# Transformer layer: stick-breaking attention, cross-attention and convolutional gated feed-forward network

A Trainium2 kernel in Tile, and a series of changes to it. Each change is traced through the code, then its result is given.

The kernel keeps nearly every matmul operand as a high and a low float32r part made by `split`, and `mm3` adds three partial products into one PSUM accumulation. Sixteen stick-breaking heads run while generators feed in the projections of later heads and the memory projections. After that come an output projection with layer norm, four cross-attention heads, a second projection with layer norm, and a gated convolutional feed-forward whose up and down projections use seven block products in place of eight. Weights pass through the two-slot tags `wraw` and `whl`, intermediates go through DRAM tiles, and pools are opened and closed on both sides of SBUF as the phases change. Semaphores generated from tile accesses order the engines, and a slot is written again only when every access to its earlier tile has finished.

## The inputs

The reference program's inputs, by name, type and shape:

~~~text
x: float32 [1, 1024, 1024]
mem: float32 [1, 256, 1024]
ln_g: float32 [1, 3, 1024]
ln_b: float32 [1, 3, 1024]
mix_wo: float32 [1, 1024, 1024]
sb_win: float32 [1, 1024, 3072]
fox_win: float32 [0, 1024, 3088]
fox_bf: float32 [0, 16]
ml_win: float32 [0, 1024, 3080]
ml_bi: float32 [0, 4]
ml_bf: float32 [0, 4]
gla_win: float32 [0, 1024, 3088]
gla_wa2: float32 [0, 16, 512]
gla_ba: float32 [0, 512]
gla_norm_g: float32 [0, 256]
xa_wq: float32 [1, 1024, 1024]
xa_wkv: float32 [1, 1024, 2048]
xa_wo: float32 [1, 1024, 1024]
ffn_up: float32 [1, 1024, 5632]
ffn_conv: float32 [1, 3, 1, 5632]
ffn_conv_b: float32 [1, 5632]
ffn_down: float32 [1, 2816, 1024]
~~~

## The kernel

This version passes the check below.

~~~python
from contextlib import ExitStack
import numpy as np
import concourse.bass as bass
import concourse.tile as tile
import concourse.bacc as bacc
from concourse import mybir
from concourse.bass_utils import run_bass_kernel_spmd
from concourse.masks import make_identity
F32 = mybir.dt.float32
R = mybir.dt.float32r
AF = mybir.ActivationFunctionType
ALU = mybir.AluOpType
AX = mybir.AxisListType
PSUM = bass.MemoryType.PSUM
DRAM = bass.MemoryType.DRAM
P = 128
D = 1024
T = 1024
KT = D // P
NTB = T // P
H = 16
M = 256
XH = 4
NFF = 22
ALPHA = 2.0 ** 0.25
EPS = 1e-5
def trunk(ctx, tc, out, xT, xn, memT, wqk, wv, wo, xq, xk, xv, xo, up, cw, dn, lng, lnb):
    nc = tc.nc
    pool = tc.tile_pool
    const = ctx.enter_context(pool(name="const", bufs=1))
    wrawp = ctx.enter_context(pool(name="wraw", bufs=2))
    whlp = ctx.enter_context(pool(name="whl", bufs=2))
    smallp = ctx.enter_context(pool(name="small", bufs=4))
    ps = ctx.enter_context(pool(name="ps", bufs=1, space=PSUM))
    dram = ctx.enter_context(pool(name="dram", bufs=1, space=DRAM))
    ident = const.tile([P, P], F32, name="ident")
    make_identity(nc, ident)
    mhalf = const.tile([P, 1], F32, name="mhalf")
    nc.vector.memset(mhalf, -0.5)
    o_d = [dram.tile([P, KT, P], F32, name=f"o_d{i}") for i in range(NTB)]
    o2_d = [dram.tile([P, KT, P], F32, name=f"o2_d{i}") for i in range(NTB)]
    km_d = [dram.tile([P, M], F32, name=f"km_d{i}") for i in range(KT)]
    vm_d = dram.tile([P, 2, D], F32, name="vm_d")
    h1_d = [dram.tile([P, D], F32, name=f"h1_d{i}") for i in range(NTB)]
    h2_d = [dram.tile([P, D], F32, name=f"h2_d{i}") for i in range(NTB)]
    def acc_tile(shape=(P, 512), name="acc"):
        return ps.tile(list(shape), F32, name=name, tag="acc", bufs=2)
    def pv_tile(shape=(P, 512), name="pv"):
        return ps.tile(list(shape), F32, name=name, tag="pv", bufs=2)
    def z_tile(shape=(P, 512), name="z"):
        return ps.tile(list(shape), F32, name=name, tag="z", bufs=2)
    def tp_tile(shape=(P, 512), name="tp"):
        return ps.tile(list(shape), F32, name=name, tag="tp", bufs=2)
    def split(src, hi, lo, eng_hi="act", eng_lo="dve"):
        if eng_hi == "act":
            nc.scalar.copy(out=hi, in_=src)
        elif eng_hi == "dve":
            nc.vector.tensor_copy(out=hi, in_=src)
        else:
            nc.gpsimd.tensor_scalar(out=hi, in0=src, scalar1=1.0, scalar2=0.0, op0=ALU.mult, op1=ALU.add)
        if eng_lo == "dve":
            nc.vector.tensor_tensor(out=lo, in0=src, in1=hi.bitcast(F32), op=ALU.subtract)
        else:
            nc.gpsimd.tensor_tensor(out=lo, in0=src, in1=hi.bitcast(F32), op=ALU.subtract)
    def load_w(src, eng_hi="pool", eng_lo="pool", dst=None, raw=None):
        if raw is None:
            raw = wrawp.tile([P, 1024], F32, name="wraw")
        nc.sync.dma_start(out=raw, in_=src)
        if dst is None:
            hl = whlp.tile([P, 2, 1024], R, name="whl")
        else:
            hl = dst
        split(raw, hl[:, 0], hl[:, 1], eng_hi, eng_lo)
        return hl
    def mm3(o, lh, ll, rh, rl, first, last):
        nc.tensor.matmul(o, lhsT=lh, rhs=rh, start=first, stop=False)
        nc.tensor.matmul(o, lhsT=lh, rhs=rl, start=False, stop=False)
        nc.tensor.matmul(o, lhsT=ll, rhs=rh, start=False, stop=last)
    xTc = ExitStack()
    xTp = xTc.enter_context(pool(name="xTp", bufs=1, side="right"))
    att_c = ExitStack()
    att = att_c.enter_context(pool(name="att", bufs=1))
    att2 = att_c.enter_context(pool(name="att2", bufs=1))
    att3_c = ExitStack()
    att3 = att3_c.enter_context(pool(name="att3", bufs=1))
    xh = xTp.tile([P, KT, T], R, name="xh")
    xl = xTp.tile([P, KT, T], R, name="xl")
    keep = []
    for i in range(3):
        kb = att.tile([P, T + 1], F32, name=f"keep{i}")
        nc.gpsimd.memset(kb[:, T:T + 1], 1.0)
        keep.append(kb)
    def halves():
        return ((n, slice(512 * n, 512 * n + 512)) for n in range(2))
    def qk_tiles(h):
        return [(att2 if h % 2 else att3).tile([P, T], R, name=f"{n}{h % 2}") for n in ("q1", "q2", "k1")]
    def evacuate(acc, n=512):
        pj = att.tile([P, 512], F32, name="pj", bufs=3)
        nc.scalar.copy(out=pj[:, :n], in_=acc)
        return pj[:, :n]
    def qk_out(qk, acc, ns):
        q1, q2, k1 = qk
        pj = evacuate(acc)
        for dst, r in ((q1, slice(0, 64)), (k1, slice(64, 128))):
            nc.scalar.copy(out=dst[r, ns], in_=pj[r])
        nc.gpsimd.tensor_tensor(out=q1[64:128, ns], in0=pj[0:64], in1=q1[0:64, ns].bitcast(F32), op=ALU.subtract)
        nc.gpsimd.tensor_tensor(out=k1[0:64, ns], in0=pj[64:128], in1=k1[64:128, ns].bitcast(F32), op=ALU.subtract)
        nc.sync.dma_start(out=q2[0:64, ns].bitcast(F32), in_=q1[64:128, ns].bitcast(F32))
        nc.sync.dma_start(out=q2[64:128, ns].bitcast(F32), in_=q1[0:64, ns].bitcast(F32))
    def v_out(vst, acc, n):
        vT = evacuate(acc)
        tp = tp_tile((P, 4, 2, 64), name="tpv")
        for b in range(4):
            nc.tensor.transpose(out=tp[:, b], in_=vT[:, P * b:P * b + P], identity=ident)
        vs = vst[:, 4 * n:4 * n + 4]
        split(tp, vs[:, :, :, 0:64], vs[:, :, :, 64:128])
        nc.gpsimd.tensor_scalar(out=vs[:, :, :, 128:192], in0=vs[:, :, :, 0:64].bitcast(F32),
                                scalar1=1.0, scalar2=0.0, op0=ALU.mult, op1=ALU.add)
    CHUNK = 512
    def proj_part(w, acc, kt, ns):
        mm3(acc, w[:, 0, kt], w[:, 1, kt], xh[:, kt, ns], xl[:, kt, ns], kt == 0, kt == KT - 1)
    def weights(src):
        raw = wrawp.tile([P, 1024], F32, name="wraw")
        nc.sync.dma_start(out=raw, in_=src)
        hl = whlp.tile([P, 2, 1024], R, name="whl")
        for c in range(0, 1024, CHUNK):
            split(raw[:, c:c + CHUNK], hl[:, 0, c:c + CHUNK], hl[:, 1, c:c + CHUNK], "pool", "pool")
        return hl.rearrange("p a (k m) -> p a k m", k=KT)
    def vst_tile(pr):
        return (att2 if pr % 2 else att3).tile([P, KT, 2, 192], R, name=f"vst{pr % 2}")
    heads = {}
    pairs = {}
    ready = {0}
    def proj_steps():
        for h in range(1, H):
            w = weights(wqk[h])
            qk = heads[1] if h == 1 else qk_tiles(h)
            for n, ns in halves():
                acc = acc_tile(name="qkacc")
                for kt in range(KT):
                    proj_part(w, acc, kt, ns)
                    yield
                qk_out(qk, acc, ns)
            heads[h] = qk
            ready.add(h)
            pr = (h + 1) // 2
            if pr < H // 2:
                n = 1 - h % 2
                w = weights(wv[pr])
                if n == 0:
                    pairs[pr] = pairs[1] if pr == 1 else vst_tile(pr)
                acc = acc_tile(name="vtacc")
                for kt in range(KT):
                    proj_part(w, acc, kt, slice(512 * n, 512 * n + 512))
                    yield
                v_out(pairs[pr], acc, n)
    def z_piece(h, i, sig):
        q1, q2, k1 = heads[h]
        tb = slice(P * i, P * i + P)
        S = P * (i + 1)
        off = T - S
        kb = keep[state["units"] % 3]
        state["units"] += 1
        c = S if S <= 512 else 384 if S == 640 else 512
        for (a, b) in reversed([(0, c), (c, S)] if c < S else [(0, S)]):
            z = z_tile()
            nc.tensor.matmul(z[:, :b - a], lhsT=q1[:, tb], rhs=k1[:, a:b], start=True, stop=False)
            nc.tensor.matmul(z[:, :b - a], lhsT=q2[:, tb], rhs=k1[:, a:b], start=False, stop=True)
            nc.scalar.activation(out=kb[:, off + a:off + b], in_=z[:, :b - a], func=AF.Sigmoid, scale=-0.125)
            nc.scalar.activation(out=sig[:, a:b], in_=z[:, :b - a], func=AF.Sigmoid, scale=0.125)
        nc.gpsimd.affine_select(out=kb[:, T - P:T], in_=kb[:, T - P:T], pattern=[[-1, P]], base=-1,
                                channel_multiplier=1, compare_op=ALU.is_ge, fill=1.0)
        nc.gpsimd.affine_select(out=sig[:, S - P:S], in_=sig[:, S - P:S], pattern=[[-1, P]], base=-1,
                                channel_multiplier=1, compare_op=ALU.is_ge, fill=0.0)
        kr = kb[:, off:T][:, ::-1]
        nc.vector.tensor_tensor_scan(out=kr, data0=kr, data1=kr, initial=1.0, op0=ALU.mult, op1=ALU.bypass)
        nc.vector.tensor_tensor(out=sig[:, :S], in0=sig[:, :S], in1=kb[:, off + 1:T + 1], op=ALU.mult)
    def t_piece(sigs, d, b0):
        last = b0 == 2 * d
        slots = [(b0, 0), (b0, 1)] + ([(b0 + 1, 1)] if last else [(b0 + 1, 0), (b0 + 1, 1)])
        wT = att.tile([P, 2, 4, P], R, name="wT", bufs=4)
        tp = tp_tile((P, 4, P))
        for k, (j, u) in enumerate(slots):
            nc.tensor.transpose(out=tp[:, k], in_=sigs[2 * d + u][:, P * j:P * j + P], identity=ident)
        k = len(slots)
        split(tp[:, :k], wT[:, 0, :k], wT[:, 1, :k])
        return wT
    def pv_piece(h, d, b0, wT, pv):
        vst, hh = pairs[h // 2], h % 2
        for j in (b0, b0 + 1):
            last = j == 2 * d + 1
            sl = slice(2, 3) if last else slice(2 * (j - b0), 2 * (j - b0) + 2)
            o = pv[:, int(last):]
            nc.tensor.matmul(o, lhsT=vst[:, j, hh, 0:P], rhs=wT[:, 0, sl], start=j == 0, stop=False)
            nc.tensor.matmul(o, lhsT=vst[:, j, hh, 64:192], rhs=wT[:, 1, sl], start=False, stop=last)
    def o_piece(h, d, pv):
        r = slice(64 * (h % 2), 64 * (h % 2) + 64)
        if h % 2 == 0 and d == 3:
            state["oT"] = att.tile([P, NTB, P], F32, name="oT", bufs=2)
        t1 = att.tile([64, 2, P], F32, name="pv1", bufs=2)
        nc.scalar.copy(out=t1, in_=pv[64:128])
        nc.vector.tensor_tensor(out=state["oT"][r, 2 * d:2 * d + 2], in0=pv[0:64], in1=t1, op=ALU.add)
        if h % 2 == 1:
            for i in (2 * d, 2 * d + 1):
                nc.sync.dma_start(out=o_d[i][:, h // 2], in_=state["oT"][:, i])
    ATT_PE = 0.109 * 36 * 2 + 0.218 * 20
    LEAD = -5
    LAG = 2
    def attention(others):
        seq = [(h, q) for h in range(H) for q in (((3, 0), (2, 1)) if h < H - 1 else ((2, 1), (0, 3)))]
        clock = {"t": 0.0, "n": 0}
        pend = []
        def spend(dt):
            clock["t"] += dt
            if clock["t"] > (H - 1) * ATT_PE:
                return
            while clock["n"] < LEAD + 24 * clock["t"] / ATT_PE:
                clock["n"] += 1
                next(others, None)
        def z_steps(h, quad, sigs):
            while h not in ready:
                next(others)
                clock["n"] += 1
            sig = att.tile([P, 18 * P], F32, name="sig", bufs=2)
            c = 0
            for d in quad:
                for i in (2 * d, 2 * d + 1):
                    sigs[i] = sig[:, c:c + P * (i + 1)]
                    c += P * (i + 1)
                    z_piece(h, i, sigs[i])
                    yield 0.109 * (i + 1)
        def flush():
            h, d, b0, wT, pv = pend.pop(0)
            pv_piece(h, d, b0, wT, pv)
            if b0 == 2 * d:
                o_piece(h, d, pv)
            return 0.436
        def t_steps(h, quad, sigs):
            for d in quad:
                pv = None
                for b0 in range(0, 2 * d + 2, 2):
                    wT = t_piece(sigs, d, b0)
                    yield 0.109 * (4 if b0 < 2 * d else 3)
                    if pv is None:
                        pv = pv_tile((P, 2, P), name="pv")
                    pend.append((h, d, b0, wT, pv))
                    if len(pend) > LAG:
                        yield flush()
        spend(0.0)
        sigs = {}
        for dt in z_steps(*seq[0], sigs):
            spend(dt)
        for g, hq in enumerate(seq):
            nxt = {}
            zs = z_steps(*seq[g + 1], nxt) if g + 1 < len(seq) else iter(())
            tz = tt = 0.0
            for dt in t_steps(*hq, sigs):
                tt += dt
                spend(dt)
                while tz < tt * 18 / 34:
                    dz = next(zs, None)
                    if dz is None:
                        break
                    tz += dz
                    spend(dz)
            for dz in zs:
                spend(dz)
            if seq[min(g + 2, len(seq) - 1)][0] == H - 1:
                state["att3 done"] = True
            sigs = nxt
        while pend:
            spend(flush())
    mem_c = ExitStack()
    wts = []
    def mem_steps():
        mp = mem_c.enter_context(pool(name="memp", bufs=1, side="right", reuse_waits="tile"))
        wop = mem_c.enter_context(pool(name="wop", bufs=1, side="right", reuse_waits="tile"))
        state["rp"] = mem_c.enter_context(pool(name="rp", bufs=2, side="right", reuse_waits="tile"))
        mh = mp.tile([P, KT, M], R, name="mh")
        ml = mp.tile([P, KT, M], R, name="ml")
        for k4 in range(2):
            mraw = wrawp.tile([P, 4, M], F32, name="wraw")
            ks = slice(4 * k4, 4 * k4 + 4)
            nc.sync.dma_start(out=mraw, in_=memT[:, ks])
            split(mraw, mh[:, ks], ml[:, ks], "pool", "pool")
        for n, ns in halves():
            accs = [acc_tile(name="vacc") for m in range(2)]
            for k2 in range(KT // 2):
                w = load_w(xv[n, k2], "pool", "pool", raw=mp.tile([P, 1024], F32, name="xraw", bufs=2)).rearrange("p a (k m) -> p a k m", k=2)
                for k in range(2):
                    kt = 2 * k2 + k
                    for m in range(2):
                        ms = slice(P * m, P * m + P)
                        mm3(accs[m], mh[:, kt, ms], ml[:, kt, ms], w[:, 0, k], w[:, 1, k], kt == 0, kt == KT - 1)
                        yield
            for m in range(2):
                nc.sync.dma_start(out=vm_d[:, m, ns], in_=evacuate(accs[m]))
        for dq in range(KT):
            w = load_w(xk[dq], "pool", "pool", raw=mp.tile([P, 1024], F32, name="xraw", bufs=2)).rearrange("p a (k m) -> p a k m", k=KT)
            wts.append(load_w(wo[dq], "act", "dve", wop.tile([P, 2, D], R, name=f"wo{dq}")))
            acc = acc_tile((P, M), name="kacc")
            for kt in range(KT):
                mm3(acc, w[:, 0, kt], w[:, 1, kt], mh[:, kt], ml[:, kt], kt == 0, kt == KT - 1)
                if kt % 2:
                    yield
            nc.sync.dma_start(out=km_d[dq], in_=evacuate(acc, M))
    def other_steps():
        yield from proj_steps()
        xTc.close()
        while not state["att3 done"]:
            yield
        att3_c.close()
        yield from mem_steps()
    heads[0], heads[1], pairs[0], pairs[1] = qk_tiles(0), qk_tiles(1), vst_tile(0), vst_tile(1)
    w0, wv0 = [], []
    for k2 in range(KT // 2):
        for src, lst in ((wqk[0], w0), (wv[0], wv0)):
            cs = slice(2 * P * k2, 2 * P * k2 + 2 * P)
            if k2 == 0:
                lst += [wrawp.tile([P, 1024], F32, name="wraw"), whlp.tile([P, 2, 1024], R, name="whl")]
            nc.sync.dma_start(out=lst[0][:, cs], in_=src[:, cs])
            split(lst[0][:, cs], lst[1][:, 0, cs], lst[1][:, 1, cs], "pool", "pool")
        for kt in (2 * k2, 2 * k2 + 1):
            xr = att.tile([P, 18 * P], F32, name="sig", bufs=2)
            for n, ns in halves():
                nc.sync.dma_start(out=xr[:, ns], in_=xT[kt, :, ns])
                split(xr[:, ns], xh[:, kt, ns], xl[:, kt, ns])
    w0, wv0 = (w[1].rearrange("p a (k m) -> p a k m", k=KT) for w in (w0, wv0))
    accs = [acc_tile(name="qkacc") for n in range(2)]
    vccs = [pv_tile(name="vtacc") for n in range(2)]
    for kt in range(KT):
        for w, cc in ((w0, accs), (wv0, vccs)):
            for n, ns in halves():
                proj_part(w, cc[n], kt, ns)
    for n, ns in halves():
        qk_out(heads[0], accs[n], ns)
    for n, ns in halves():
        v_out(pairs[0], vccs[n], n)
    state = {"units": 0, "att3 done": False}
    others = other_steps()
    attention(others)
    for _ in others:
        pass
    def load_ln(p, n):
        g = p.tile([P, D], F32, name="lng", bufs=1)
        b = p.tile([P, D], F32, name="lnb", bufs=1)
        nc.sync.dma_start(out=g, in_=lng[n:n + 1].broadcast_to([P, D]))
        nc.sync.dma_start(out=b, in_=lnb[n:n + 1].broadcast_to([P, D]))
        return g, b
    def layer_norm(r, g, b, spread=False):
        st = smallp.tile([P, 2, 6], F32, name="st")
        for c in range(2):
            nc.vector.bn_stats(out=st[:, c], in_=r[:, 512 * c:512 * c + 512])
        mv = smallp.tile([P, 2], F32, name="mv")
        nc.vector.bn_aggr(out=mv, in_=st)
        rs = smallp.tile([P, 1], F32, name="rs")
        nc.vector.tensor_scalar(out=rs, in0=mv[:, 1:2], scalar1=EPS, scalar2=None, op0=ALU.add)
        nc.gpsimd.tensor_tensor(out=rs, in0=rs, in1=mhalf, op=ALU.pow)
        if spread:
            nm = smallp.tile([P, 1], F32, name="nm")
            nc.vector.scalar_tensor_tensor(out=nm, in0=mv[:, 0:1], scalar=-1.0, in1=rs, op0=ALU.mult, op1=ALU.mult)
            nc.scalar.activation(out=r, in_=r, func=AF.Identity, scale=rs, bias=nm)
            nc.gpsimd.tensor_tensor(out=r, in0=r, in1=g, op=ALU.mult)
            nc.vector.tensor_tensor(out=r, in0=r, in1=b, op=ALU.add)
            return
        for c in range(2):
            cs = slice(512 * c, 512 * c + 512)
            nc.vector.scalar_tensor_tensor(out=r[:, cs], in0=r[:, cs], scalar=mv[:, 0:1], in1=g[:, cs],
                                           op0=ALU.subtract, op1=ALU.mult)
            nc.vector.scalar_tensor_tensor(out=r[:, cs], in0=r[:, cs], scalar=rs, in1=b[:, cs],
                                           op0=ALU.mult, op1=ALU.add)
    def out_ln(k, i, src, wts, res, rp, gb, dst_d, evac):
        ob = wrawp.tile([P, KT, P], F32, name="wraw")
        nc.scalar.dma_start(out=ob, in_=src[i])
        obhl = whlp.tile([P, 2, KT, P], R, name="whl")
        split(ob, obhl[:, 0], obhl[:, 1])
        r = rp.tile([P, D], F32, name="r")
        nc.scalar.dma_start(out=r, in_=res[i])
        accs = [(pv_tile if k % 2 else acc_tile)(name="yacc") for n in range(2)]
        for kt in range(KT):
            for n in range(2):
                ns = slice(512 * n, 512 * n + 512)
                mm3(accs[n], obhl[:, 0, kt], obhl[:, 1, kt], wts[kt][:, 0, ns], wts[kt][:, 1, ns],
                    kt == 0, kt == KT - 1)
        for n in range(2):
            ns = slice(512 * n, 512 * n + 512)
            nc.vector.scalar_tensor_tensor(out=r[:, ns], in0=r[:, ns], scalar=ALPHA, in1=accs[n],
                                           op0=ALU.mult, op1=ALU.add)
        layer_norm(r, *gb)
        nc.sync.dma_start(out=dst_d[i], in_=r)
        for c in range(2):
            tp = tp_tile((P, 4, P))
            for b in range(4):
                nc.tensor.transpose(out=tp[:, b], in_=r[:, P * (4 * c + b):P * (4 * c + b) + P], identity=ident)
            evac(i, c, tp)
    att_c.close()
    h1c = ExitStack()
    h1p = h1c.enter_context(pool(name="h1p", bufs=1, reuse_waits="tile"))
    h1h = h1p.tile([P, KT, T], R, name="h1h")
    h1l = h1p.tile([P, KT, T], R, name="h1l")
    def h1_evac(i, c, tp):
        split(tp, h1h[:, 4 * c:4 * c + 4, P * i:P * i + P], h1l[:, 4 * c:4 * c + 4, P * i:P * i + P])
    with ExitStack() as c1:
        lnp = c1.enter_context(pool(name="ln1", bufs=1, side="right", reuse_waits="tile"))
        gb = load_ln(lnp, 0)
        for k, i in enumerate((4, 5, 2, 3, 0, 1, 6, 7)):
            out_ln(k, i, o_d, wts, xn, state["rp"], gb, h1_d, h1_evac)
    mem_c.close()
    wo2c = ExitStack()
    wo2p = wo2c.enter_context(pool(name="wo2p", bufs=1, side="right", reuse_waits="tile"))
    wts2 = [wo2p.tile([P, 2, D], R, name=f"wo2{kt}") for kt in range(KT)]
    with ExitStack() as c2:
        xp = c2.enter_context(pool(name="xp", bufs=2, side="right", reuse_waits="tile"))
        for hd in range(XH):
            kraw = xp.tile([P, 2, M], F32, name="kraw", bufs=1)
            for d in range(2):
                nc.sync.dma_start(out=kraw[:, d], in_=km_d[2 * hd + d])
            vraw = xp.tile([P, 2, M], F32, name="vraw", bufs=1)
            nc.sync.dma_start(out=vraw, in_=vm_d[:, :, M * hd:M * hd + M])
            kh = xp.tile([P, 2, 2, M], R, name="kh", bufs=1)
            vh = xp.tile([P, 2, 2, M], R, name="vh", bufs=1)
            split(kraw, kh[:, 0], kh[:, 1], "pool", "pool")
            split(vraw, vh[:, 0], vh[:, 1], "pool", "pool")
            w = [load_w(xq[2 * hd + d], "pool", "pool").rearrange("p a (k m) -> p a k m", k=KT) for d in range(2)]
            if hd > 0:
                for kt in ((0, 1, 2), (3, 4, 5), (6, 7))[hd - 1]:
                    load_w(xo[kt], "pool", "pool", wts2[kt])
            for th in range(2):
                ts = slice(512 * th, 512 * th + 512)
                q2 = xp.tile([P, 2, 2, 512], R, name="q2T")
                for d in range(2):
                    acc = acc_tile(name="q2acc")
                    for kt in range(KT):
                        mm3(acc, w[d][:, 0, kt], w[d][:, 1, kt], h1h[:, kt, ts], h1l[:, kt, ts],
                            kt == 0, kt == KT - 1)
                    split(acc, q2[:, 0, d], q2[:, 1, d])
                pT = xp.tile([P, 2, 2, 512], R, name="pT")
                for b in range(4):
                    bs = slice(P * b, P * b + P)
                    s = z_tile((P, M), name="sc")
                    for d in range(2):
                        mm3(s, q2[:, 0, d, bs], q2[:, 1, d, bs], kh[:, 0, d], kh[:, 1, d], d == 0, d == 1)
                    nm = smallp.tile([P, 1], F32, name="nm")
                    nc.vector.reduce_max(out=nm, in_=s, axis=AX.X)
                    nc.vector.tensor_scalar(out=nm, in0=nm, scalar1=-1.0 / 16.0, scalar2=None, op0=ALU.mult)
                    p = xp.tile([P, M], F32, name="p", bufs=4)
                    sm = smallp.tile([P, 1], F32, name="sm")
                    nc.scalar.activation(out=p, in_=s, func=AF.Exp, bias=nm, scale=1.0 / 16.0, accum_out=sm)
                    nc.vector.reciprocal(out=sm, in_=sm)
                    nc.vector.tensor_scalar(out=p, in0=p, scalar1=sm, scalar2=None, op0=ALU.mult)
                    tp = tp_tile((P, 2, P), name="tpp")
                    for m in range(2):
                        nc.tensor.transpose(out=tp[:, m], in_=p[:, P * m:P * m + P], identity=ident)
                    split(tp, pT[:, 0, :, bs], pT[:, 1, :, bs])
                for d in range(2):
                    acc = pv_tile(name="o2acc")
                    for m in range(2):
                        vs = slice(P * d, P * d + P)
                        mm3(acc, vh[:, 0, m, vs], vh[:, 1, m, vs], pT[:, 0, m], pT[:, 1, m], m == 0, m == 1)
                    o2 = xp.tile([P, 4, P], F32, name="o2")
                    nc.scalar.copy(out=o2, in_=acc.rearrange("p (a b) -> p a b", a=4))
                    for b in range(4):
                        nc.sync.dma_start(out=o2_d[4 * th + b][:, 2 * hd + d], in_=o2[:, b])
    h1c.close()
    b4c = ExitStack()
    b4p = b4c.enter_context(pool(name="b4p", bufs=1, reuse_waits="tile"))
    bs = {n: b4p.tile([P, 2, 4, 512], R, name=f"b_{n}") for n in ("11", "21-11", "22", "12-22")}
    h2c = ExitStack()
    h2p = h2c.enter_context(pool(name="h2p", bufs=1, reuse_waits="tile"))
    h2f = h2p.tile([P, KT, T], F32, name="h2f")
    def h2_evac(i, c, tp):
        th, cs = i // 4, slice(P * (i % 4), P * (i % 4) + P)
        ts = slice(P * i, P * i + P)
        nc.scalar.copy(out=h2f[:, 4 * c:4 * c + 4, ts], in_=tp)
        if c == th:
            d = bs[("11", "22")[th]]
            split(h2f[:, 4 * c:4 * c + 4, ts], d[:, 0, :, cs], d[:, 1, :, cs])
        if c == 1:
            d = bs[("21-11", "12-22")[th]]
            t = lnp.tile([P, 4, P], F32, name="bt", bufs=2)
            x, y = h2f[:, 0:4, ts], h2f[:, 4:8, ts]
            x, y = (x, y) if th else (y, x)
            nc.gpsimd.tensor_tensor(out=t, in0=x, in1=y, op=ALU.subtract)
            split(t, d[:, 0, :, cs], d[:, 1, :, cs])
    with ExitStack() as c3:
        lnp = c3.enter_context(pool(name="ln2", bufs=1, side="right", reuse_waits="tile"))
        rp = c3.enter_context(pool(name="rp2", bufs=2, side="right", reuse_waits="tile"))
        gb = load_ln(lnp, 1)
        for i in range(NTB):
            out_ln(i, i, o2_d, wts2, h1_d, rp, gb, h2_d, h2_evac)
    wo2c.close()
    e1c = ExitStack()
    b3p = e1c.enter_context(pool(name="b3p", bufs=1, side="right", reuse_waits="tile"))
    bs.update({n: b3p.tile([P, 2, 4, 512], R, name=f"b_{n}") for n in ("11+22", "11+12", "21+22")})
    e1a = e1c.enter_context(pool(name="e1a", bufs=1, side="right", reuse_waits="tile"))
    def operands(ch):
        raws = []
        for c in range(2):
            raw = wrawp.tile([P, 1024], F32, name="wraw")
            nc.sync.dma_start(out=raw, in_=up[ch + c])
            raws += [raw[:, 0:512], raw[:, 512:1024]]
        a11, a12, a21, a22 = raws
        first = whlp.tile([P, 2, 2, 512], R, name="whl")
        ops = {}
        for n, x, y, op in (("22", a22, None, None), ("21+22", a21, a22, ALU.add), ("11", a11, None, None),
                            ("11+12", a11, a12, ALU.add), ("11+22", a11, a22, ALU.add),
                            ("21-11", a21, a11, ALU.subtract), ("12-22", a12, a22, ALU.subtract)):
            d = first[:, len(ops)] if len(ops) < 2 else e1a.tile([P, 2, 512], R, name="ws", bufs=5)
            if y is not None:
                t = e1a.tile([P, 512], F32, name="wt", bufs=3)
                nc.vector.tensor_tensor(out=t, in0=x, in1=y, op=op)
                x = t
            split(x, d[:, 0], d[:, 1], "act", "pool")
            ops[n] = d.rearrange("p a (k m) -> p a k m", k=4)
        return ops
    def product(o, a, b, first, last):
        for k in range(4):
            mm3(o, a[:, 0, k], a[:, 1, k], b[:, 0, k], b[:, 1, k], first and k == 0, last and k == 3)
    first_ops = operands(0)
    for n, (x, y) in {"11+22": ((0, 0), (1, 1)), "11+12": ((0, 0), (0, 1)), "21+22": ((1, 0), (1, 1))}.items():
        for k in range(4):
            t = e1a.tile([P, 512], F32, name="wt", bufs=3)
            x_, y_ = (h2f[:, 4 * c + k, 512 * th:512 * th + 512] for c, th in (x, y))
            nc.gpsimd.tensor_tensor(out=t, in0=x_, in1=y_, op=ALU.add)
            split(t, bs[n][:, 0, k], bs[n][:, 1, k])
    h2c.close()
    e1b = e1c.enter_context(pool(name="e1b", bufs=1, side="right", reuse_waits="tile"))
    cws = e1b.tile([P, 2 * NFF, 4], F32, name="cws")
    nc.sync.dma_start(out=cws, in_=cw)
    us = [e1b.tile([P, T + 2], F32, name=f"u{i}") for i in range(4)]
    for u in us:
        nc.vector.memset(u[:, 0:2], 0.0)
    def up_pair(ch, ops, ua, ub):
        h0, h1 = slice(2, 514), slice(514, 1026)
        def saved(o):
            t = e1a.tile([P, 512], F32, name="ms", bufs=4)
            nc.scalar.copy(out=t, in_=o)
            return t
        def combine(out, x, y, op=ALU.add):
            nc.vector.tensor_tensor(out=out, in0=x, in1=y, op=op)
        p = z_tile(name="m4")
        product(p, ops["22"], bs["21-11"], True, True)
        s4 = saved(p)
        q = z_tile(name="m2")
        product(q, ops["21+22"], bs["11"], True, True)
        combine(ub[:, h0], q, s4)
        r = acc_tile(name="m3")
        product(r, ops["11"], bs["12-22"], True, True)
        s3 = saved(r)
        s = pv_tile(name="m5")
        product(s, ops["11+12"], bs["22"], True, True)
        combine(ua[:, h1], s, s3)
        t = tp_tile(name="m1")
        product(t, ops["11+22"], bs["11+22"], True, True)
        combine(s3, t, s3)
        combine(s4, t, s4)
        combine(s3, s3, q, ALU.subtract)
        combine(s4, s4, s, ALU.subtract)
        q = acc_tile(name="m6")
        product(q, ops["21-11"], bs["11+12"], True, True)
        combine(ub[:, h1], q, s3)
        s = pv_tile(name="m7")
        product(s, ops["12-22"], bs["21+22"], True, True)
        combine(ua[:, h0], s, s4)
    def conv(u, ch, cv):
        for th in range(2):
            ts = slice(512 * th, 512 * th + 512)
            nc.vector.tensor_scalar(out=cv[:, ts], in0=u[:, 2 + 512 * th:514 + 512 * th], scalar1=cws[:, ch, 2:3],
                                    scalar2=cws[:, ch, 3:4], op0=ALU.mult, op1=ALU.add)
            for tap in range(2):
                nc.vector.scalar_tensor_tensor(out=cv[:, ts], in0=u[:, tap + 512 * th:tap + 512 * th + 512],
                                               scalar=cws[:, ch, tap:tap + 1], in1=cv[:, ts],
                                               op0=ALU.mult, op1=ALU.add)
    g_d = [dram.tile([P, T], F32, name=f"g_d{j}") for j in range(NFF)]
    for j in range(0, NFF, 2):
        gate = []
        for half in range(2):
            ch = j + NFF * half
            up_pair(ch, operands(ch) if ch else first_ops, *us[2 * half:2 * half + 2])
            for c in range(2):
                cv = e1b.tile([P, T], F32, name=f"cv{2 * half + c}")
                conv(us[2 * half + c], ch + c, cv)
                if half == 0:
                    nc.scalar.activation(out=cv, in_=cv, func=AF.Gelu_apprx_tanh)
                    gate.append(cv)
                else:
                    nc.vector.tensor_tensor(out=cv, in0=gate[c], in1=cv, op=ALU.mult)
                    nc.sync.dma_start(out=g_d[j + c], in_=cv)
    e1c.close()
    b4c.close()
    NH = NFF // 2
    plans = {1: (("11", "22", ALU.add), ("11", "22", ALU.add)),
             2: (("21", "22", ALU.add), ("11",)),
             3: (("11",), ("12", "22", ALU.subtract)),
             4: (("22",), ("21", "11", ALU.subtract)),
             5: (("11", "12", ALU.add), ("22",)),
             6: (("21", "11", ALU.subtract), ("11", "12", ALU.add)),
             7: (("12", "22", ALU.subtract), ("21", "22", ALU.add))}
    with ExitStack() as c4:
        ea = c4.enter_context(pool(name="ea", bufs=1, reuse_waits="tile"))
        ep = c4.enter_context(pool(name="ep", bufs=1, reuse_waits="tile"))
        g_raw = {}
        def g_block(n, kt):
            th, kh = int(n[0]) - 1, int(n[1]) - 1
            if (n, kt) not in g_raw:
                if n == "21":
                    t = ea.tile([P, 512], F32, name="g21", bufs=NH + 2)
                elif n == "11":
                    if kt % 2 == 0:
                        g_raw["pair"] = ep.tile([P, 2, 512], F32, name="g11", bufs=6)
                    t = g_raw["pair"][:, kt % 2]
                else:
                    t = (ea if n == "22" and kt < 4 else ep).tile([P, 512], F32, name=f"g{n}_{kt}")
                g_raw[n, kt] = t
                nc.sync.dma_start(out=t, in_=g_d[NH * kh + kt][:, 512 * th:512 * th + 512])
            return g_raw[n, kt]
        w_kept, w_free = {}, []
        def w_blocks(ns, kt):
            ts = {}
            for n in ns:
                if n == "22":
                    if kt in w_kept:
                        ts[n] = w_kept[kt]
                        continue
                    t = w_kept[kt] = ea.tile([P, 512], F32, name="g21", bufs=NH + 2)
                else:
                    if not w_free:
                        pair = wrawp.tile([P, 2, 512], F32, name="wraw")
                        w_free.extend((pair[:, 0], pair[:, 1]))
                    t = w_free.pop(0)
                ts[n] = t
                kh, nh = int(n[0]) - 1, int(n[1]) - 1
                nc.sync.dma_start(out=t, in_=dn[NH * kh + kt][:, 512 * nh:512 * nh + 512])
            return ts
        def operand(plan, blocks, d, lo, add):
            x = blocks[plan[0]]
            if len(plan) > 1:
                t = ea.tile([P, 512], F32, name="sum", bufs=4)
                add.tensor_tensor(out=t, in0=x, in1=blocks[plan[1]], op=plan[2])
                x = t
            split(x, d[:, 0], d[:, 1], "act", lo)
        def operands2(ms, kt, a, w):
            need = [sorted({n for m in ms for n in plans[m][s] if isinstance(n, str)}) for s in range(2)]
            gs, ws = {n: g_block(n, kt) for n in need[0]}, w_blocks(need[1], kt)
            for k, m in enumerate(ms):
                operand(plans[m][0], gs, a[k], "dve", nc.vector)
                operand(plans[m][1], ws, w[k], "pool", nc.gpsimd if m == 7 and kt % 3==0 else nc.vector)
        def rows(n):
            th, nh = int(n[0]) - 1, int(n[1]) - 1
            return [(4 * th + b, slice(512 * nh, 512 * nh + 512)) for b in range(4)]
        ys_ = {n: [None] * 4 for n in ("11", "12", "21", "22")}
        rs = [ep.tile([P, D], F32, name=f"y{i}") for i in range(NTB)]
        for n in ys_:
            ys_[n] = [rs[i][:, ns] for i, ns in rows(n)]
        def residual(n, b):
            i, ns = rows(n)[b]
            t = ep.tile([P, 512], F32, name="h2r", bufs=4)
            nc.sync.dma_start(out=t, in_=h2_d[i][:, ns])
            return t
        def plus(n, b, x, y, op=ALU.add, scale=None, eng=None):
            if scale is None:
                (eng or nc.vector).tensor_tensor(out=ys_[n][b], in0=x, in1=y, op=op)
            else:
                nc.vector.scalar_tensor_tensor(out=ys_[n][b], in0=x, scalar=scale, in1=y, op0=ALU.mult, op1=op)
        def finish(i):
            layer_norm(rs[i], *gb, spread=i not in (2, 3))
            for n in range(2):
                ns = slice(512 * n, 512 * n + 512)
                (nc.scalar if n else nc.sync).dma_start(out=out[i, :, ns], in_=rs[i][:, ns])
        def down(y, b, a, w, kt):
            bb = slice(P * b, P * b + P)
            mm3(y[b], a[:, 0, bb], a[:, 1, bb], w[:, 0], w[:, 1], kt == 0, kt == NH - 1)
        def operand_tiles():
            a = ea.tile([P, 2, 2, 512], R, name="aop", bufs=3)
            w = whlp.tile([P, 2, 2, 512], R, name="whl")
            return (a[:, 0], a[:, 1]), (w[:, 0], w[:, 1])
        c11, c12, c21, c22 = (ys_[n] for n in ("11", "12", "21", "22"))
        banks = [acc_tile, acc_tile, pv_tile, pv_tile, z_tile, z_tile, tp_tile, tp_tile]
        for ms in ((2, 4), (6, 1)):
            ys = [[f(name="y") for f in banks[4 * k:4 * k + 4]] for k in range(2)]
            for kt in range(NH):
                a, w = operand_tiles()
                operands2(ms, kt, a, w)
                for k in range(2):
                    for b in range(4):
                        down(ys[k], b, a[k], w[k], kt)
                if ms == (6, 1):
                    if 3 <= kt < 7:
                        b = kt - 3
                        plus("22", b, residual("22", b), c21[b], ALU.subtract, ALPHA)
                        plus("21", b, c21[b], c11[b])
                    elif kt >= 7:
                        b = kt - 7
                        plus("21", b, residual("21", b), c21[b], ALU.add, ALPHA)
            for b in range(4):
                if ms == (2, 4):
                    nc.scalar.copy(out=c21[b], in_=ys[0][b])
                    nc.scalar.copy(out=c11[b], in_=ys[1][b])
                else:
                    t = ep.tile([P, 512], F32, name="h2r", bufs=4)
                    nc.scalar.copy(out=t, in_=ys[0][b])
                    plus("11", b, c11[b], ys[1][b])
                    plus("22", b, c22[b], ys[1][b])
                    plus("22", b, c22[b], t, eng=nc.gpsimd)
        gb = load_ln(ep, 2)
        LATE = 4
        LN_AT = [(5, 2), (5, 6), (5, 10), (7, 3)]
        for n, m in enumerate((3, 5, 7)):
            y = [f(name="y") for f in banks[4 * (n % 2):4 * (n % 2) + 4]]
            late = []
            for kt in range(NH):
                if m < 7 or kt < NH - LATE:
                    if kt % 2 == 0:
                        a, w = operand_tiles()
                    at, wt = a[kt % 2], w[kt % 2]
                else:
                    if kt == NH - 2:
                        a = ea.tile([P, 2, 2, 512], R, name="aop", bufs=3)
                    at = a[:, kt - NH + 2] if kt >= NH - 2 else ep.tile([P, 2, 512], R, name="g11", bufs=6)
                    wt = ep.tile([P, 2, 512], R, name="g11", bufs=6)
                    late.append((kt, at, wt))
                operands2((m,), kt, [at], [wt])
                if m < 7 or kt < NH - LATE:
                    for b in range(4):
                        down(y, b, at, wt, kt)
                if 3 <= kt < 7:
                    b = kt - 3
                    if m == 3:
                        plus("11", b, residual("11", b), c11[b], ALU.add, ALPHA)
                    if m == 5:
                        plus("12", b, residual("12", b), c12[b], ALU.add, ALPHA)
                if (m, kt) in LN_AT:
                    finish(4 + LN_AT.index((m, kt)))
            for b in range(4):
                for kt, a, w in late:
                    down(y, b, a, w, kt)
                if m == 3:
                    nc.scalar.copy(out=c12[b], in_=y[b])
                    plus("22", b, c22[b], y[b])
                elif m == 5:
                    plus("12", b, c12[b], y[b])
                    plus("11", b, c11[b], y[b], ALU.subtract)
                else:
                    plus("11", b, c11[b], y[b])
                    finish(b)
def kernel(**inputs):
    x = np.asarray(inputs["x"])[0]
    mem = np.asarray(inputs["mem"])[0]
    win = np.asarray(inputs["sb_win"])[0]
    wkv = np.asarray(inputs["xa_wkv"])[0]
    def cols(w, m):
        n = w.shape[1] // m
        return w.reshape(KT, P, n, m).transpose(2, 1, 0, 3)
    cw = np.concatenate([np.asarray(inputs["ffn_conv"])[0][:, 0], np.asarray(inputs["ffn_conv_b"])], 0)
    arrays = {
        "xT": x.T.reshape(KT, P, T),
        "xn": x.reshape(NTB, P, D),
        "memT": mem.T.reshape(KT, P, M).transpose(1, 0, 2),
        "wqk": np.concatenate([cols(win[:, :D], 64), cols(win[:, D:2 * D], 64)], -1).reshape(H, P, D),
        "wv": cols(win[:, 2 * D:], P).reshape(KT, P, D),
        "wo": np.asarray(inputs["mix_wo"])[0].reshape(KT, P, D),
        "xq": cols(np.asarray(inputs["xa_wq"])[0], P).reshape(KT, P, D),
        "xk": cols(wkv[:, :D], P).reshape(KT, P, D),
        "xv": wkv[:, D:].reshape(KT // 2, 2, P, 2, 512).transpose(3, 0, 2, 1, 4).reshape(2, KT // 2, P, D),
        "xo": np.asarray(inputs["xa_wo"])[0].reshape(KT, P, D),
        "up": cols(np.asarray(inputs["ffn_up"])[0], P).reshape(2 * NFF, P, D),
        "cw": cw.reshape(4, 2 * NFF, P).transpose(2, 1, 0),
        "dn": np.asarray(inputs["ffn_down"])[0].reshape(NFF, P, D),
        "lng": np.asarray(inputs["ln_g"])[0],
        "lnb": np.asarray(inputs["ln_b"])[0],
    }
    arrays = {k: np.ascontiguousarray(v) for k, v in arrays.items()}
    nc = bacc.Bacc("TRN2", target_bir_lowering=False, num_devices=1)
    aps = {k: nc.dram_tensor(f"in_{k}", v.shape, F32, kind="ExternalInput").ap() for k, v in arrays.items()}
    out = nc.dram_tensor("out_0_dram", (NTB, P, D), F32, kind="ExternalOutput").ap()
    with tile.TileContext(nc, schedule_with_timeline_sim=True) as tc, ExitStack() as ctx:
        trunk(ctx, tc, out, **aps)
    r = run_bass_kernel_spmd(nc, [{f"in_{k}": v for k, v in arrays.items()}], core_ids=[0])
    return r.results[0]["out_0_dram"].reshape(1, T, D)
~~~

## The check

Each version is built for the chip and then run in the instruction-level simulator with its race detector on. The run must end, and the outputs must be finite and agree with the reference within bounds. A version can fail by a data race (a PSUM bank conflict among them), a semaphore race, a deadlock, NaN or inf, wrong values, a read of memory that it has not written, or a refusal by the build. The simulator fills memory that was never written with NaN and refuses most reads of bytes that still belong to an earlier tile. Tile gives a tile its slot at its first write; tiles of one tag take their slots in the order in which the code first writes them, while other ready work may be reordered; a deadlock over slots is found when the kernel is built.

## Change 1, to the kernel above

~~~diff
--- before.py
+++ after.py
@@ -663,7 +663,7 @@
             else:
                 nc.vector.scalar_tensor_tensor(out=ys_[n][b], in0=x, scalar=scale, in1=y, op0=ALU.mult, op1=op)
         def finish(i):
-            layer_norm(rs[i], *gb, spread=i not in (2, 3))
+            layer_norm(rs[i], *gb, spread=i in (4,6,0,1))
             for n in range(2):
                 ns = slice(512 * n, 512 * n + 512)
                 (nc.scalar if n else nc.sync).dma_start(out=out[i, :, ns], in_=rs[i][:, ns])
@@ -738,8 +738,10 @@
                     nc.scalar.copy(out=c12[b], in_=y[b])
                     plus("22", b, c22[b], y[b])
                 elif m == 5:
+                    t = ep.tile([P, 512], F32, name="h2r", bufs=4)
+                    nc.scalar.copy(out=t, in_=y[b])
                     plus("12", b, c12[b], y[b])
-                    plus("11", b, c11[b], y[b], ALU.subtract)
+                    plus("11", b, c11[b], t, ALU.subtract, eng=nc.gpsimd)
                 else:
                     plus("11", b, c11[b], y[b])
                     finish(b)
~~~

The change narrows the rows for which `finish` takes the `spread` path to 4, 6, 0 and 1, and in pass `m == 5` copies `y[b]` into an `h2r` tile that GpSimd subtracts from `c11[b]`. Two things are to be checked: whether the four `h2r` slots are free when these copies claim them, and whether `c11[b]` takes its updates in an order that keeps its value.

Tag `h2r` has four slots. In pass `m == 5`, `residual("12", b)` takes four tiles at kt 3 to 6. Each has one reader, the `plus("12", ...)` beside it, which needs a DMA from `h2_d` and the `c12[b]` copied at the end of pass 3. Both stand earlier in the code. The copies into `t` follow kt 10, so each claims a slot whose reader can always run. One GpSimd subtract releases each `t`, and no later line takes `h2r`. The slots come free without a circle.

`c11[b]` receives product 4 by copy, then product 1, the residual in pass 3, minus `t` in pass 5, and `plus("11", b, c11[b], y[b])` in pass 7 before `finish(b)`. Every step reads what the step before wrote, so semaphores keep the order across VectorE and GpSimd. The PSUM page of the Trainium skill bars GpSimd from PSUM; `t` lies in SBUF.

Rows 5 and 7 now take the other branch of `layer_norm`. Both branches compute (r − mean)·rs·g + b, so the output keeps its value up to rounding.

Verdict: it passes the check.

Result: the version passed the check.

## Change 2, to the kernel above

~~~diff
--- before.py
+++ after.py
@@ -477,7 +477,7 @@
             split(h2f[:, 4 * c:4 * c + 4, ts], d[:, 0, :, cs], d[:, 1, :, cs])
         if c == 1:
             d = bs[("21-11", "12-22")[th]]
-            t = lnp.tile([P, 4, P], F32, name="bt", bufs=2)
+            t = lnp.tile([P, 4, P], F32, name="bt", bufs=3)
             x, y = h2f[:, 0:4, ts], h2f[:, 4:8, ts]
             x, y = (x, y) if th else (y, x)
             nc.gpsimd.tensor_tensor(out=t, in0=x, in1=y, op=ALU.subtract)
~~~

The change gives the `bt` tag in pool `ln2` three slots instead of two, for the difference tile that `h2_evac` writes. Two things are to be checked: whether `ln2` and `rp2` still fit in SBUF beside `wo2p`, `b4p` and `h2p`, and whether each `bt` tile stays intact until both operations of its `split` have read it.

While `c3` is open, the bytes per partition are `wraw` 8192, `whl` 16384, `b4p` 4 × 16384 = 65536, `h2p` 32768, `wo2p` 8 × 8192 = 65536 and `rp2` 2 × 4096 = 8192. `ln2` holds two 4096-byte rows plus three `bt` tiles of 2048, which is 14336. `const` and `small` add 544 and 768 with each tile rounded up to 32 bytes. The sum is 212256. The SBUF page of the Trainium skill gives about 208 KiB usable, 212992 bytes, so the third slot fits.

`h2_evac` takes one `bt` tile per row, when `c == 1`, so eight in all. GpSimd writes it with the subtract; then `split` reads it twice, in the ScalarE copy to the high part and in the VectorE subtract for the low part. Both outputs lie in `b4p`, which stays open past this phase.

A tile's slot is released only after all three accesses. The fourth row therefore waits for both reads of the first row's tile, and those reads wait for no later `bt` tile. Each difference stays intact.

Verdict: it passes the check.

Result: the version passed the check.

## Change 3, to the kernel above

~~~diff
--- before.py
+++ after.py
@@ -644,7 +644,7 @@
             gs, ws = {n: g_block(n, kt) for n in need[0]}, w_blocks(need[1], kt)
             for k, m in enumerate(ms):
                 operand(plans[m][0], gs, a[k], "dve", nc.vector)
-                operand(plans[m][1], ws, w[k], "pool", nc.gpsimd if m == 7 and kt % 3==0 else nc.vector)
+                operand(plans[m][1], ws, w[k], "pool", nc.vector)
         def rows(n):
             th, nh = int(n[0]) - 1, int(n[1]) - 1
             return [(4 * th + b, slice(512 * nh, 512 * nh + 512)) for b in range(4)]
@@ -654,7 +654,7 @@
             ys_[n] = [rs[i][:, ns] for i, ns in rows(n)]
         def residual(n, b):
             i, ns = rows(n)[b]
-            t = ep.tile([P, 512], F32, name="h2r", bufs=4)
+            t = ea.tile([P, 512], F32, name="sum", bufs=4)
             nc.sync.dma_start(out=t, in_=h2_d[i][:, ns])
             return t
         def plus(n, b, x, y, op=ALU.add, scale=None, eng=None):
~~~

The change puts all operand sums of the down projection on VectorE and moves the tile of `residual` from the `h2r` tag of `ep` to the `sum` tag of `ea`. Two things are to be checked: whether every `sum` tile can be released without waiting on a later tile of that tag, and whether `plus` reads each residual before its slot is written again.

Tag `sum` has four slots of 2048 bytes, and the residual tile has the same shape. Pass `(6, 1)` takes four sums per kt, plus one residual from kt 3. A sum is read only by the two operations of its `split`, which write `aop` or `whl`, or `g11` for late operands of pass 7. Earlier holders of `aop` and `whl` are released by matmuls that stand earlier in the code, on operands made earlier. In pass 7 the late operands take six `g11` tiles for six slots, whose input blocks are last read in pass 5. Every release therefore depends on earlier code only, and no sum waits on a later tile of the tag.

A residual is written by a DMA from `h2_d` and read by one `plus`. The other input is `c21[b]`, `c11[b]` or `c12[b]`, each written before the `residual` call, so the read can always proceed. The slot is released after that read, and the next sum or DMA in it waits for the release.

VectorE computes the same sums that GpSimd computed at every third kt of pass 7, so the operands do not change.

Verdict: it passes the check.

Result: the version passed the check.

## Change 4, on top of change 2

~~~diff
--- before.py
+++ after.py
@@ -38,7 +38,7 @@
     mhalf = const.tile([P, 1], F32, name="mhalf")
     nc.vector.memset(mhalf, -0.5)
     o_d = [dram.tile([P, KT, P], F32, name=f"o_d{i}") for i in range(NTB)]
-    o2_d = [dram.tile([P, KT, P], F32, name=f"o2_d{i}") for i in range(NTB)]
+    o2_d = [[dram.tile([P, n, P], F32, name=f"o2_d{i}_{n}") for n in (6, 2)] for i in range(NTB)]
     km_d = [dram.tile([P, M], F32, name=f"km_d{i}") for i in range(KT)]
     vm_d = dram.tile([P, 2, D], F32, name="vm_d")
     h1_d = [dram.tile([P, D], F32, name=f"h1_d{i}") for i in range(NTB)]
@@ -371,9 +371,13 @@
                                            op0=ALU.mult, op1=ALU.add)
     def out_ln(k, i, src, wts, res, rp, gb, dst_d, evac):
         ob = wrawp.tile([P, KT, P], F32, name="wraw")
-        nc.scalar.dma_start(out=ob, in_=src[i])
         obhl = whlp.tile([P, 2, KT, P], R, name="whl")
-        split(ob, obhl[:, 0], obhl[:, 1])
+        k0 = 0
+        for part in src[i] if isinstance(src[i], list) else [src[i]]:
+            ks = slice(k0, k0 + part.shape[1])
+            k0 = ks.stop
+            nc.scalar.dma_start(out=ob[:, ks], in_=part)
+            split(ob[:, ks], obhl[:, 0, ks], obhl[:, 1, ks])
         r = rp.tile([P, D], F32, name="r")
         nc.scalar.dma_start(out=r, in_=res[i])
         accs = [(pv_tile if k % 2 else acc_tile)(name="yacc") for n in range(2)]
@@ -460,7 +464,8 @@
                     o2 = xp.tile([P, 4, P], F32, name="o2")
                     nc.scalar.copy(out=o2, in_=acc.rearrange("p (a b) -> p a b", a=4))
                     for b in range(4):
-                        nc.sync.dma_start(out=o2_d[4 * th + b][:, 2 * hd + d], in_=o2[:, b])
+                        dst = o2_d[4 * th + b][hd == XH - 1]
+                        nc.sync.dma_start(out=dst[:, (2 * hd + d) % 6], in_=o2[:, b])
     h1c.close()
     b4c = ExitStack()
     b4p = b4c.enter_context(pool(name="b4p", bufs=1, reuse_waits="tile"))
@@ -482,30 +487,41 @@
             x, y = (x, y) if th else (y, x)
             nc.gpsimd.tensor_tensor(out=t, in0=x, in1=y, op=ALU.subtract)
             split(t, d[:, 0, :, cs], d[:, 1, :, cs])
+    def up_raw(c, raw=None):
+        if raw is None:
+            raw = wrawp.tile([P, 1024], F32, name="wraw")
+        nc.sync.dma_start(out=raw, in_=up[c])
+        return raw
+    def first_operands(raw, t):
+        a21, a22 = raw[:, 0:512], raw[:, 512:1024]
+        first = whlp.tile([P, 2, 2, 512], R, name="whl")
+        split(a22, first[:, 0, 0], first[:, 0, 1], "act", "pool")
+        nc.vector.tensor_tensor(out=t, in0=a21, in1=a22, op=ALU.add)
+        split(t, first[:, 1, 0], first[:, 1, 1], "act", "pool")
+        return first
     with ExitStack() as c3:
         lnp = c3.enter_context(pool(name="ln2", bufs=1, side="right", reuse_waits="tile"))
         rp = c3.enter_context(pool(name="rp2", bufs=2, side="right", reuse_waits="tile"))
         gb = load_ln(lnp, 1)
         for i in range(NTB):
             out_ln(i, i, o2_d, wts2, h1_d, rp, gb, h2_d, h2_evac)
+        raw0, raw1 = up_raw(1), up_raw(NFF + 1, rp.tile([P, D], F32, name="r"))
+        early = [first_operands(raw, lnp.tile([P, 512], F32, name="bt", bufs=3)) for raw in (raw0, raw1)]
     wo2c.close()
     e1c = ExitStack()
     b3p = e1c.enter_context(pool(name="b3p", bufs=1, side="right", reuse_waits="tile"))
     bs.update({n: b3p.tile([P, 2, 4, 512], R, name=f"b_{n}") for n in ("11+22", "11+12", "21+22")})
     e1a = e1c.enter_context(pool(name="e1a", bufs=1, side="right", reuse_waits="tile"))
     def operands(ch):
-        raws = []
-        for c in range(2):
-            raw = wrawp.tile([P, 1024], F32, name="wraw")
-            nc.sync.dma_start(out=raw, in_=up[ch + c])
-            raws += [raw[:, 0:512], raw[:, 512:1024]]
-        a11, a12, a21, a22 = raws
-        first = whlp.tile([P, 2, 2, 512], R, name="whl")
-        ops = {}
-        for n, x, y, op in (("22", a22, None, None), ("21+22", a21, a22, ALU.add), ("11", a11, None, None),
-                            ("11+12", a11, a12, ALU.add), ("11+22", a11, a22, ALU.add),
+        raw = up_raw(ch + 1) if ch else raw0
+        first = early.pop(0) if early else first_operands(raw, e1a.tile([P, 512], F32, name="wt", bufs=3))
+        a21, a22 = raw[:, 0:512], raw[:, 512:1024]
+        raw = up_raw(ch)
+        a11, a12 = raw[:, 0:512], raw[:, 512:1024]
+        ops = {"22": first[:, 0], "21+22": first[:, 1]}
+        for n, x, y, op in (("11", a11, None, None), ("11+12", a11, a12, ALU.add), ("11+22", a11, a22, ALU.add),
                             ("21-11", a21, a11, ALU.subtract), ("12-22", a12, a22, ALU.subtract)):
-            d = first[:, len(ops)] if len(ops) < 2 else e1a.tile([P, 2, 512], R, name="ws", bufs=5)
+            d = ops[n] = e1a.tile([P, 2, 512], R, name="ws", bufs=5)
             if y is not None:
                 t = e1a.tile([P, 512], F32, name="wt", bufs=3)
                 nc.vector.tensor_tensor(out=t, in0=x, in1=y, op=op)
@@ -517,12 +533,13 @@
         for k in range(4):
             mm3(o, a[:, 0, k], a[:, 1, k], b[:, 0, k], b[:, 1, k], first and k == 0, last and k == 3)
     first_ops = operands(0)
+    NV, NL = 2, 4
     for n, (x, y) in {"11+22": ((0, 0), (1, 1)), "11+12": ((0, 0), (0, 1)), "21+22": ((1, 0), (1, 1))}.items():
         for k in range(4):
             t = e1a.tile([P, 512], F32, name="wt", bufs=3)
             x_, y_ = (h2f[:, 4 * c + k, 512 * th:512 * th + 512] for c, th in (x, y))
-            nc.gpsimd.tensor_tensor(out=t, in0=x_, in1=y_, op=ALU.add)
-            split(t, bs[n][:, 0, k], bs[n][:, 1, k])
+            (nc.vector if k < NV else nc.gpsimd).tensor_tensor(out=t, in0=x_, in1=y_, op=ALU.add)
+            split(t, bs[n][:, 0, k], bs[n][:, 1, k], "act", "dve" if k < NL else "pool")
     h2c.close()
     e1b = e1c.enter_context(pool(name="e1b", bufs=1, side="right", reuse_waits="tile"))
     cws = e1b.tile([P, 2 * NFF, 4], F32, name="cws")
~~~

The change splits each `o2_d` tile in two, prepares the "22" and "21+22" operands of two up-projection chunks before `wo2c.close()`, and moves part of the `bs` preparation to VectorE. Two things are to be checked: whether every entry `operands` returns has the layout `product` indexes, and whether each `early` entry reaches the chunk whose weights it was built from.

`first` is a `whl` tile of shape [128, 2, 2, 512], and `ops = {"22": first[:, 0], "21+22": first[:, 1]}` stores two views of shape [128, 2, 512]. The loop over the other five names ends with `ops[n] = d.rearrange("p a (k m) -> p a k m", k=4)`, which makes [128, 2, 4, 128] of those five only. `product` indexes `a[:, 0, k]`. On a rearranged entry this is a 128 × 128 block; on `first[:, 0]` it is column k alone, with a free dimension of 1.

The first product of `up_pair` is `product(p, ops["22"], bs["21-11"], True, True)`. The TensorE page of the Trainium skill defines a matmul as `lhsT.T @ rhs`, so one weight column gives one output partition, while `p` is a `z_tile` with 128.

`early` holds the operands of `up[1]` and `up[NFF + 1]`. `operands(0)` pops the first and `operands(22)` would pop the second, so each chunk gets its own weights. The layout fault remains, and building stops at the first matmul of the first `up_pair`.

Verdict: the build refuses it.

Result: the version was refused by the build.

~~~text
AssertionError: matmul output partition dimension mismatch: expected 1 (lhsT free dimension), but got 128
  line 596, in trunk: up_pair(ch, operands(ch) if ch else first_ops, *us[2 * half:2 * half + 2])
  line 559, in up_pair: product(p, ops["22"], bs["21-11"], True, True)
  line 534, in product: mm3(o, a[:, 0, k], a[:, 1, k], b[:, 0, k], b[:, 1, k], first and k == 0, last and k == 3)
  line 76, in mm3: nc.tensor.matmul(o, lhsT=lh, rhs=rh, start=first, stop=False)
~~~

## Change 5, on top of change 2

~~~diff
--- before.py
+++ after.py
@@ -38,7 +38,7 @@
     mhalf = const.tile([P, 1], F32, name="mhalf")
     nc.vector.memset(mhalf, -0.5)
     o_d = [dram.tile([P, KT, P], F32, name=f"o_d{i}") for i in range(NTB)]
-    o2_d = [dram.tile([P, KT, P], F32, name=f"o2_d{i}") for i in range(NTB)]
+    o2_d = [[dram.tile([P, n, P], F32, name=f"o2_d{i}_{n}") for n in (6, 2)] for i in range(NTB)]
     km_d = [dram.tile([P, M], F32, name=f"km_d{i}") for i in range(KT)]
     vm_d = dram.tile([P, 2, D], F32, name="vm_d")
     h1_d = [dram.tile([P, D], F32, name=f"h1_d{i}") for i in range(NTB)]
@@ -371,9 +371,13 @@
                                            op0=ALU.mult, op1=ALU.add)
     def out_ln(k, i, src, wts, res, rp, gb, dst_d, evac):
         ob = wrawp.tile([P, KT, P], F32, name="wraw")
-        nc.scalar.dma_start(out=ob, in_=src[i])
         obhl = whlp.tile([P, 2, KT, P], R, name="whl")
-        split(ob, obhl[:, 0], obhl[:, 1])
+        k0 = 0
+        for part in src[i] if isinstance(src[i], list) else [src[i]]:
+            ks = slice(k0, k0 + part.shape[1])
+            k0 = ks.stop
+            nc.scalar.dma_start(out=ob[:, ks], in_=part)
+            split(ob[:, ks], obhl[:, 0, ks], obhl[:, 1, ks])
         r = rp.tile([P, D], F32, name="r")
         nc.scalar.dma_start(out=r, in_=res[i])
         accs = [(pv_tile if k % 2 else acc_tile)(name="yacc") for n in range(2)]
@@ -460,7 +464,8 @@
                     o2 = xp.tile([P, 4, P], F32, name="o2")
                     nc.scalar.copy(out=o2, in_=acc.rearrange("p (a b) -> p a b", a=4))
                     for b in range(4):
-                        nc.sync.dma_start(out=o2_d[4 * th + b][:, 2 * hd + d], in_=o2[:, b])
+                        dst = o2_d[4 * th + b][hd == XH - 1]
+                        nc.sync.dma_start(out=dst[:, (2 * hd + d) % 6], in_=o2[:, b])
     h1c.close()
     b4c = ExitStack()
     b4p = b4c.enter_context(pool(name="b4p", bufs=1, reuse_waits="tile"))
@@ -482,47 +487,58 @@
             x, y = (x, y) if th else (y, x)
             nc.gpsimd.tensor_tensor(out=t, in0=x, in1=y, op=ALU.subtract)
             split(t, d[:, 0, :, cs], d[:, 1, :, cs])
+    def up_raw(c, raw=None):
+        if raw is None:
+            raw = wrawp.tile([P, 1024], F32, name="wraw")
+        nc.sync.dma_start(out=raw, in_=up[c])
+        return raw
+    def first_operands(raw, t):
+        a21, a22 = raw[:, 0:512], raw[:, 512:1024]
+        first = whlp.tile([P, 2, 2, 512], R, name="whl")
+        split(a22, first[:, 0, 0], first[:, 0, 1], "act", "pool")
+        nc.vector.tensor_tensor(out=t, in0=a21, in1=a22, op=ALU.add)
+        split(t, first[:, 1, 0], first[:, 1, 1], "act", "pool")
+        return first
     with ExitStack() as c3:
         lnp = c3.enter_context(pool(name="ln2", bufs=1, side="right", reuse_waits="tile"))
         rp = c3.enter_context(pool(name="rp2", bufs=2, side="right", reuse_waits="tile"))
         gb = load_ln(lnp, 1)
         for i in range(NTB):
             out_ln(i, i, o2_d, wts2, h1_d, rp, gb, h2_d, h2_evac)
+        raw0, raw1 = up_raw(1), up_raw(NFF + 1, rp.tile([P, D], F32, name="r"))
+        early = [first_operands(raw, lnp.tile([P, 512], F32, name="bt", bufs=3)) for raw in (raw0, raw1)]
     wo2c.close()
     e1c = ExitStack()
     b3p = e1c.enter_context(pool(name="b3p", bufs=1, side="right", reuse_waits="tile"))
     bs.update({n: b3p.tile([P, 2, 4, 512], R, name=f"b_{n}") for n in ("11+22", "11+12", "21+22")})
     e1a = e1c.enter_context(pool(name="e1a", bufs=1, side="right", reuse_waits="tile"))
     def operands(ch):
-        raws = []
-        for c in range(2):
-            raw = wrawp.tile([P, 1024], F32, name="wraw")
-            nc.sync.dma_start(out=raw, in_=up[ch + c])
-            raws += [raw[:, 0:512], raw[:, 512:1024]]
-        a11, a12, a21, a22 = raws
-        first = whlp.tile([P, 2, 2, 512], R, name="whl")
-        ops = {}
-        for n, x, y, op in (("22", a22, None, None), ("21+22", a21, a22, ALU.add), ("11", a11, None, None),
-                            ("11+12", a11, a12, ALU.add), ("11+22", a11, a22, ALU.add),
+        raw = up_raw(ch + 1) if ch else raw0
+        first = early.pop(0) if early else first_operands(raw, e1a.tile([P, 512], F32, name="wt", bufs=3))
+        a21, a22 = raw[:, 0:512], raw[:, 512:1024]
+        raw = up_raw(ch)
+        a11, a12 = raw[:, 0:512], raw[:, 512:1024]
+        ops = {"22": first[:, 0], "21+22": first[:, 1]}
+        for n, x, y, op in (("11", a11, None, None), ("11+12", a11, a12, ALU.add), ("11+22", a11, a22, ALU.add),
                             ("21-11", a21, a11, ALU.subtract), ("12-22", a12, a22, ALU.subtract)):
-            d = first[:, len(ops)] if len(ops) < 2 else e1a.tile([P, 2, 512], R, name="ws", bufs=5)
+            d = ops[n] = e1a.tile([P, 2, 512], R, name="ws", bufs=5)
             if y is not None:
                 t = e1a.tile([P, 512], F32, name="wt", bufs=3)
                 nc.vector.tensor_tensor(out=t, in0=x, in1=y, op=op)
                 x = t
             split(x, d[:, 0], d[:, 1], "act", "pool")
-            ops[n] = d.rearrange("p a (k m) -> p a k m", k=4)
-        return ops
+        return {n: d.rearrange("p a (k m) -> p a k m", k=4) for n, d in ops.items()}
     def product(o, a, b, first, last):
         for k in range(4):
             mm3(o, a[:, 0, k], a[:, 1, k], b[:, 0, k], b[:, 1, k], first and k == 0, last and k == 3)
     first_ops = operands(0)
+    NV, NL = 2, 4
     for n, (x, y) in {"11+22": ((0, 0), (1, 1)), "11+12": ((0, 0), (0, 1)), "21+22": ((1, 0), (1, 1))}.items():
         for k in range(4):
             t = e1a.tile([P, 512], F32, name="wt", bufs=3)
             x_, y_ = (h2f[:, 4 * c + k, 512 * th:512 * th + 512] for c, th in (x, y))
-            nc.gpsimd.tensor_tensor(out=t, in0=x_, in1=y_, op=ALU.add)
-            split(t, bs[n][:, 0, k], bs[n][:, 1, k])
+            (nc.vector if k < NV else nc.gpsimd).tensor_tensor(out=t, in0=x_, in1=y_, op=ALU.add)
+            split(t, bs[n][:, 0, k], bs[n][:, 1, k], "act", "dve" if k < NL else "pool")
     h2c.close()
     e1b = e1c.enter_context(pool(name="e1b", bufs=1, side="right", reuse_waits="tile"))
     cws = e1b.tile([P, 2 * NFF, 4], F32, name="cws")
~~~

The change splits each `o2_d` tile in two, builds the "22" and "21+22" operands of two chunks early, and rearranges all operands at the return of `operands`. Two things are to be checked: whether the `wraw` and `whl` slots held by `raw0` and `early` let later tiles of those tags be written, and whether `early.pop(0)` hands each chunk its own operands.

After the last `out_ln`, `raw0` takes one `wraw` slot and `up_raw(0)` in `operands(0)` the other; `raw1` is an `r` tile of `rp2`, read only by `first_operands`, so its bytes come free for `e1a` without any later `wraw` tile. `first_operands` reads `raw0` into `whl` and `bt`; in `operands` the readers of both `wraw` tiles write `ws`, with five slots for five operands, and `wt`, with three rotating slots. They wait for no later `wraw` tile, so `up_raw(23)` and `up_raw(22)` get slots in turn. The two `early` entries fill both `whl` slots. The next `whl` tile belongs to `operands(2)` and waits for the products of `ops["22"]` and `ops["21+22"]` in `up_pair` of chunk 0, which stands earlier. Both tags move on.

`early` is built in the order `up[1]`, `up[23]`. `first_ops = operands(0)` pops the first. The loop reuses `first_ops` for chunk 0, so the next call is `operands(22)`, which pops the entry of `up[23]`. Later calls find the list empty and build their own.

The return rearranges all seven entries to [128, 2, 4, 128], and the split `o2_d` reads back as 6 + 2 columns in order.

Verdict: it passes the check.

Result: the version passed the check.

## Change 6, on top of change 5

~~~diff
--- before.py
+++ after.py
@@ -482,7 +482,7 @@
             split(h2f[:, 4 * c:4 * c + 4, ts], d[:, 0, :, cs], d[:, 1, :, cs])
         if c == 1:
             d = bs[("21-11", "12-22")[th]]
-            t = lnp.tile([P, 4, P], F32, name="bt", bufs=3)
+            t = lnp.tile([P, 4, P], F32, name="bt", bufs=2)
             x, y = h2f[:, 0:4, ts], h2f[:, 4:8, ts]
             x, y = (x, y) if th else (y, x)
             nc.gpsimd.tensor_tensor(out=t, in0=x, in1=y, op=ALU.subtract)
@@ -505,16 +505,19 @@
         gb = load_ln(lnp, 1)
         for i in range(NTB):
             out_ln(i, i, o2_d, wts2, h1_d, rp, gb, h2_d, h2_evac)
-        raw0, raw1 = up_raw(1), up_raw(NFF + 1, rp.tile([P, D], F32, name="r"))
-        early = [first_operands(raw, lnp.tile([P, 512], F32, name="bt", bufs=3)) for raw in (raw0, raw1)]
+        early = {ch: (raw, first_operands(raw, lnp.tile([P, 512], F32, name="bt", bufs=2)))
+                 for ch, raw in ((0, up_raw(1)), (NFF, up_raw(NFF + 1, rp.tile([P, D], F32, name="r"))))}
     wo2c.close()
     e1c = ExitStack()
     b3p = e1c.enter_context(pool(name="b3p", bufs=1, side="right", reuse_waits="tile"))
     bs.update({n: b3p.tile([P, 2, 4, 512], R, name=f"b_{n}") for n in ("11+22", "11+12", "21+22")})
     e1a = e1c.enter_context(pool(name="e1a", bufs=1, side="right", reuse_waits="tile"))
     def operands(ch):
-        raw = up_raw(ch + 1) if ch else raw0
-        first = early.pop(0) if early else first_operands(raw, e1a.tile([P, 512], F32, name="wt", bufs=3))
+        if ch in early:
+            raw, first = early[ch]
+        else:
+            raw = up_raw(ch + 1)
+            first = first_operands(raw, e1a.tile([P, 512], F32, name="wt", bufs=3))
         a21, a22 = raw[:, 0:512], raw[:, 512:1024]
         raw = up_raw(ch)
         a11, a12 = raw[:, 0:512], raw[:, 512:1024]
~~~

The change returns `bt` to two slots and keys `early` by chunk, storing each raw tile with its operands so that `operands` reuses both instead of loading `up[ch + 1]` again. Two things are to be checked: whether two `bt` slots suffice for `h2_evac` and `first_operands`, and whether each stored raw tile still owns its bytes when `operands` reads `a21` and `a22`.

`h2_evac` takes eight `bt` tiles and `first_operands` two more. Each is released by the two reads of its own `split`, which write `b4p` or `whl`, so two slots suffice.

The tile of `up[NFF + 1]` is an `r` tile of `rp2`, which closes with `c3`, yet `operands(22)` still reads its `a21` and `a22`. From the right edge, `rp2` covered bytes 77824 to 86016. After `wo2c.close()`, `b3p` takes 49152 bytes and `e1a` the next 34816, ending at 83968. `e1a` thus reaches into either `r` slot and cannot take its bytes until that tile is released.

`operands(0)` holds both `wraw` slots, with `up[1]` and `up[0]`; its readers write `ws` and `wt` in `e1a`, so neither slot is freed. `operands(22)` needs a third `wraw` tile for `up[22]`, and every remaining read of the `r` tile combines it with `up[22]`. The circle is closed. Likewise `m4` and `m2` of chunk 0 keep both `z` slots, since `saved(p)` needs an `ms` tile of `e1a`, and the next `m4` waits.

Verdict: it deadlocks.

Result: the version deadlocked.

~~~text
DeadlockException: Deadlock detected!
Tile wraw_9685 (needed by I-9686, InstDMACopy from kernel.py::493) is waiting for a slot of tag 'wraw' (without tag= or offset=, a tile's tag is its name) of pool 'wraw' (bufs=2); all of that tag's slots are held by wraw_9427, wraw_9457.
Tile m4_9710 (needed by I-9711, InstMatmult from kernel.py::76) is waiting for a slot of tag 'z' of pool 'ps' (bufs=2); all of that tag's slots are held by m2_9581, m4_9566.
If the tiles on a line above must be live at the same time, raise bufs= for their tag or give some of them another tag.
  line 795, in kernel: with tile.TileContext(nc, schedule_with_timeline_sim=True) as tc, ExitStack() as ctx:
~~~
